# A change to a kernel

A Trainium2 kernel in Tile. Each change is traced through the code before it is run; then its result is given, and at the end why.

## The inputs

From the reference program:

~~~python
D_MODEL = 1024
BATCH = 1
SEQ = 512
DEPTH = 2
N_HEADS = 4
HEAD_DIM = 64
BR_WIDTH = N_HEADS * HEAD_DIM
N_BRANCH = 5
N_MEM = 256
ROPE_THETA = 10000.0
EPS = 1e-6
Q_BLOCK = 128
DSA_TOPK_MAX = 256
IDX_HEADS = 4
IDX_DIM = 32
KV_LATENT = 128
NSA_KV_DIM = 64
CMP_LEN = 32
CMP_STRIDE = 16
CMP_HIDDEN = 128
SLC_BLOCK = 64
SLC_TOPN = 16
WINDOW = 512
FORCE_SCORE = 1e4
N_IN = sum(n for _, n in IN_LAYOUT)
kernel_name = 'gated_parallel_hybrid_trunk'
_drawn_inputs = setup_inputs
def setup_inputs(seed: int = 0) -> dict:
    key = jax.random.key(seed)
    ks = jax.random.split(key, 24)
    f32 = jnp.float32
    def nrm(k, shape, fan_in):
        return jax.random.normal(k, shape, f32) * fan_in ** -0.5
    def gain(k, shape):
        return 1.0 + 0.02 * jax.random.normal(k, shape, f32)
    return {
        'x': jax.random.normal(ks[0], (BATCH, SEQ, D_MODEL), f32),
        'mem': jax.random.normal(ks[1], (BATCH, N_MEM, D_MODEL), f32),
        'positions': jnp.broadcast_to(jnp.arange(SEQ, dtype=jnp.int32), (BATCH, SEQ)),
        'norm_g': gain(ks[2], (DEPTH, D_MODEL)),
        'w_in': nrm(ks[3], (DEPTH, D_MODEL, N_IN), D_MODEL),
        'kv_norm': gain(ks[4], (DEPTH, KV_LATENT)),
        'w_uk': nrm(ks[5], (DEPTH, KV_LATENT, BR_WIDTH), KV_LATENT),
        'w_uv': nrm(ks[6], (DEPTH, KV_LATENT, BR_WIDTH), KV_LATENT),
        'fox_bias': jnp.linspace(1.0, 4.0, N_HEADS, dtype=f32)[None, :] + 0.1 * jax.random.normal(ks[7], (DEPTH, N_HEADS), f32),
        'nsa_pe_k': 0.1 * jax.random.normal(ks[8], (DEPTH, CMP_LEN, NSA_KV_DIM), f32),
        'nsa_pe_v': 0.1 * jax.random.normal(ks[9], (DEPTH, CMP_LEN, NSA_KV_DIM), f32),
        'nsa_wc1_k': nrm(ks[10], (DEPTH, CMP_LEN * NSA_KV_DIM, CMP_HIDDEN), CMP_LEN * NSA_KV_DIM),
        'nsa_wc2_k': nrm(ks[11], (DEPTH, CMP_HIDDEN, NSA_KV_DIM), CMP_HIDDEN),
        'nsa_wc1_v': nrm(ks[12], (DEPTH, CMP_LEN * NSA_KV_DIM, CMP_HIDDEN), CMP_LEN * NSA_KV_DIM),
        'nsa_wc2_v': nrm(ks[13], (DEPTH, CMP_HIDDEN, NSA_KV_DIM), CMP_HIDDEN),
        'mem_norm': gain(ks[14], (DEPTH, D_MODEL)),
        'w_mem_kv': nrm(ks[15], (DEPTH, D_MODEL, 2 * BR_WIDTH), D_MODEL),
        'w_branch': nrm(ks[16], (DEPTH, N_BRANCH, BR_WIDTH, D_MODEL), BR_WIDTH),
        'w_out': nrm(ks[17], (DEPTH, D_MODEL, D_MODEL), D_MODEL),
        'final_norm': gain(ks[18], (D_MODEL,)),
    }
def setup_inputs(seed=0):
    import zlib
    import numpy as np
    out = dict(_drawn_inputs(seed))
    spreads = {}
    factors = {'norm_g': 3.679,
     'kv_norm': 8.0,
     'nsa_pe_k': 8.0,
     'nsa_pe_v': 4.06,
     'mem_norm': 8.0,
     'final_norm': 2.911}
    for name, (base, spread) in spreads.items():
        noise = np.random.default_rng([zlib.crc32(name.encode()), seed]).standard_normal(out[name].shape)
        drawn = base * np.exp(spread * noise) if base else spread * noise
        out[name] = jnp.asarray(drawn.astype(out[name].dtype))
    for name, factor in factors.items():
        out[name] = (out[name] * factor).astype(out[name].dtype)
    return out
~~~

## The kernel

This version passes the check below. Parts that the changes do not touch are left out, as marked.

~~~python
from contextlib import ExitStack, nullcontext
from types import SimpleNamespace
import numpy as np
import concourse.bass as bass
import concourse.tile as tile
from concourse import mybir
from concourse._compat import with_exitstack
F32 = mybir.dt.float32
F32R = mybir.dt.float32r
BF16 = mybir.dt.bfloat16
I32 = mybir.dt.int32
AF = mybir.ActivationFunctionType
OP = mybir.AluOpType
AX = mybir.AxisListType
PSUM = bass.MemoryType.PSUM
L = 2
D = 1024
T = 512
KT = 8
NB = 4
NM = 256
# ... lines 22 to 28 stand in the diff
    ('sb_q', 256), ('sb_k', 256), ('sb_v', 256), ('sb_z', 256),
    ('nsa_q', 256), ('nsa_kc', 64), ('nsa_vc', 64), ('nsa_ks', 64), ('nsa_vs', 64),
    ('nsa_kw', 64), ('nsa_vw', 64), ('nsa_g', 12), ('nsa_z', 256),
    ('mem_q', 256), ('mem_z', 256), ('merge', 5120),
)
OFF = {}
_o = 0
# ... lines 36 to 39 left out
def _tiles():
# ... lines 41 to 44 left out
    v2 = -np.ones(128, int)
    v2[0:64] = c('nsa_vc', a(64))
    v2[64:96] = c('idx_k', a(32))
    v2[IDX_W:IDX_W + 4] = c('idx_w', a(4))
    v2[GATES:GATES + 12] = c('nsa_g', a(12))
    v2[FOXF:FOXF + 4] = c('fox_f', a(4))
    t['v2'] = v2
    t['iq'] = c('idx_q', a(128))
# ... lines 53 to 61 left out
    for p in range(2):
        for n in ('sb_q', 'sb_k', 'sb_v', 'fox_q', 'fox_k', 'fox_v', 'mem_q', 'dsa_q', 'nsa_q', 'dsa_z', 'fox_z', 'sb_z', 'nsa_z', 'mem_z'):
# ... lines 64 to 83 left out
V_NG, V_MG, V_KV, V_FB, V_PK, V_PV, V_L = 0, 8, 16, 17, 18, 34, 50
# ... lines 85 to 87 left out
def _layout(x, mem, positions, norm_g, w_in, kv_norm, w_uk, w_uv, fox_bias, nsa_pe_k, nsa_pe_v,
# ... lines 89 to 152 left out
    cb = np.zeros((128, 1024), f)
# ... lines 154 to 169 left out
def trunk(ctx: ExitStack, tc: tile.TileContext, xt, memt, pos, wall, small, vec, ca, cb, out, dbg=None):
    nc = tc.nc
    dep_info = mybir.DependencyInfo(mybir.DependencyClass.NoSync, mybir.DependencyReason.DATA)
    def after(ins, *earlier):
        for e in earlier:
            if e is not None:
                tc.add_manual_dep(ins.ins, e.ins.name, dep_info, reason="issue order")
    def pool(name, bufs=1, **kw):
        return ctx.enter_context(tc.tile_pool(name=name, bufs=bufs, **kw))
    const = pool("const")
    big = pool("big")
    wts = pool("wts")
    st = pool("st", bufs=NST)
    wk = pool("wk")
    sm = pool("sm", bufs=2)
    ps = pool("ps", space=PSUM)
    dr = pool("dr", space=bass.MemoryType.DRAM)
    def slot(name, dt=F32, shape=(128, 512)):
        return st.tile(list(shape), dt, name=name, tag="st")
    def bank(name, tag, shape=(128, 512)):
        return ps.tile(list(shape), F32, name=name, tag=tag, bufs={"pj": 3, "S": 2, "T": 3}[tag])
    posi = slot("posi", I32)
    nc.sync.dma_start(posi, bass.AP(tensor=pos.tensor, offset=pos.offset, ap=[[0, 128], [1, T]]))
    VEC = const.tile([128, V_N], F32, name="VEC")
    nc.sync.dma_start(VEC, vec)
    xs = big.tile([128, KT, T], F32, name="x0", tag="xa")
    for k in range(KT):
        nc.sync.dma_start(xs[:, k], xt[:, k])
    CA = const.tile([128, 896], F32, name="CA")
# ... lines 199 to 201 left out
    tri = CA[:, 512:640]
    cmpM = CA[:, 640:768]
    perm = CA[:, 768:896]
    def vcol(c, n=1):
        return VEC[:, c:c + n]
    ones1 = const.tile([128, 1], F32, name="ones1")
    nc.vector.memset(ones1, 1.0)
    identb = const.tile([128, 128], BF16, name="identb")
# ... lines 210 to 226 stand in the diff
        mm(out_, whi, rhi, start, False)
        mm(out_, whi, rlo, False, False)
        return mm(out_, wlo, rhi, False, stop)
    def split(raw, hi, lo, scale=None):
        if scale is None:
            nc.scalar.activation(hi, raw, AF.Copy)
            nc.vector.tensor_sub(lo, raw, hi.bitcast(F32))
        else:
            nc.scalar.activation(hi, raw, AF.Copy, scale=scale)
            nc.vector.scalar_tensor_tensor(lo, raw, scale, hi.bitcast(F32), op0=OP.mult, op1=OP.subtract)
    def load(l, key, half):
        with early():
            r = wts.tile([128, 1024], F32, name="wraw", tag="raw", bufs=2)
            nc.sync.dma_start(r, wall[l, CH[key], :, 1024 * half:1024 * half + 1024])
        return r
    def wload(l, key, half):
        r = load(l, key, half)
        with early():
            hi = wts.tile([128, 1024], F32R, name="whi", tag="whi", bufs=3)
            lo = wts.tile([128, 1024], F32R, name="wlo", tag="wlo", bufs=3)
            split(r, hi, lo)
# ... lines 248 to 250 left out
        return tc.high_priority(offset=prio[0]) if prio[0] else nullcontext()
    def rsqrt4(ss, n, cols):
        v = sm.tile([128, 4], F32, name="rs_v")[:, :cols]
        nc.vector.tensor_scalar(v, ss, 1.0 / n, EPS, op0=OP.mult, op1=OP.add)
# ... lines 255 to 257 left out
        nc.vector.tensor_scalar(b, a, -1.0, 1597463007.0, op0=OP.mult, op1=OP.add)
        y = b.bitcast(F32)
        for _ in range(3):
            t1 = sm.tile([128, 4], F32, name="rs_t")[:, :cols]
            nc.vector.scalar_tensor_tensor(t1, y, -0.5, y, op0=OP.mult, op1=OP.mult)
# ... lines 263 to 296 left out
    def rotary_tables():
# ... lines 298 to 318 left out
            o = const.tile([128, T], F32, name=name) if name[-1] == "Q" else slot(name)
# ... lines 320 to 323 left out
        tabs.tabI = dr.tile([128, 2, T], F32, name="tabI")
# ... lines 325 to 328 left out
        tabs.cosQ = table(V_INV, 0.25, "cosQ", None)
        yield
        tabs.sinQ = table(V_INV, 0.0, "sinQ", V_SGN)
        yield
    def memory_rows():
        rmem = const.tile([128, NM], F32, name="rmem")
# ... lines 335 to 341 left out
    def lnexp(*a, **k):
        i = nc.scalar.activation(*a, **k)
        after(i, state["set"])
        state["ln"].append(i)
        return i
# ... lines 347 to 351 left out
    def ln_phase():
        s1 = nc.scalar.preload_act_table_set("natural_log_exp_and_others")
        after(s1, *state["tanh"])
        state.update(tanh=[], ln=[], set=s1, set2=None, lnphase=True)
    def tanh_phase():
        s2 = nc.scalar.preload_act_table_set("exp_and_others")
        after(s2, *state["ln"])
        state.update(set2=s2, lnphase=False)
# ... lines 360 to 365 left out
        tanh(o, x, AF.Tanh, scale=0.5)
# ... lines 367 to 398 left out
    def q_stack(r, scale=0.125):
        res = []
        for a, b in ((lower, upper), (upper, lower)):
            s = slot("Qs", F32R)
            nc.scalar.activation(s[a], r[a], AF.Copy, scale=scale)
            low(s[b], r[a], s[a], scale)
            res.append(s)
        return res
    def k_stack(r, outs, kl):
        for s, a, b in ((outs[0], lower, upper), (outs[1], upper, lower)):
            nc.scalar.activation(s[a], r[a], AF.Copy)
            nc.scalar.activation(s[b], r[a], AF.Copy)
            low(kl[a], r[a], s[a], None)
# ... lines 412 to 420 left out
    def hl(raw, scale=None, n=T):
# ... lines 422 to 425 left out
    def qk(out_, Q, Ks, Kl, e, qs, ks, stop=True):
# ... lines 427 to 431 left out
        whi, wlo = w
# ... lines 433 to 450 left out
    def evac(o, i):
        cnt[0] += 1
        if cnt[0] % 2:
            nc.scalar.activation(o, i, AF.Copy)
        else:
            nc.vector.tensor_copy(o, i)
    def softmax_p(S, n, mask, sums):
        P = wk.tile([128, T], F32, name="P", tag="P", bufs=3)[:, :n]
        nm = sm.tile([128, 1], F32, name="nm", bufs=6)
        nc.vector.tensor_tensor_reduce(P, S, mask, -1.0, 3e38, OP.add, OP.min, nm)
        nc.scalar.activation(P, P, AF.Exp, bias=nm, scale=-1.0, accum_out=sums)
# ... lines 462 to 466 left out
        o = wk.tile([128, T], F32, name="PT", tag="PT", bufs=3)[:, :128 * nblk]
# ... lines 468 to 475 left out
    def causal_block(i, heads, sums, mask, V, res):
        n = 128 * (i + 1)
        Y, last = None, {}
        for h in range(4):
            S = bank("S", "S")
            heads(h, i, S[:, :max(n, 256)], slice(128 * i, 128 * i + 128), slice(0, max(n, 256)))
            P = softmax_p(S[:, :n], n, mask, sums[:, h:h + 1])
            PT = transposed(P, i + 1)
            if Y is None:
                Y = bank("Y", "T", (128, 2, 128))
# ... lines 486 to 502 left out
        for pr in range(2):
# ... lines 504 to 508 left out
    def y_tiles():
        a = wk.tile([128, 2, T], F32R, name="yhi", tag="yhi", bufs=2)
        b = wk.tile([128, 2, T], F32R, name="ylo", tag="ylo", bufs=2)
        return a, b
    def yt(name, bufs=2):
# ... lines 514 to 522 left out
    tabs = SimpleNamespace()
    def run(gen):
        for _ in gen:
            pass
    def weave(*gens):
        live = [[0.0, 1.0 / n, k, g] for k, (g, n) in enumerate(gens)]
        while live:
            w = min(live, key=lambda x: (x[0], x[2]))
            w[0] += w[1]
            if next(w[3], "end") == "end":
                live.remove(w)
    def chain(*gens):
        for g in gens:
            yield from g
    def layer(l, xs, ssq):
        vo = l * V_L
        lv = SimpleNamespace()
        def norm():
            lv.wsm = wk.tile([128, 704], F32, name="wsm", tag="wsm", bufs=1)
            nc.sync.dma_start(lv.wsm, small[l])
            rb = rows_sb(rowb(rsqrt4(ssq, D, 4), 4), T, "rb")
            h_hi = big.tile([128, KT, T], F32R, name="h_hi", tag="hhi")
            h_lo = big.tile([128, KT, T], F32R, name="h_lo", tag="hlo")
            for k in range(KT):
                hr = slot("hr")
                nc.vector.scalar_tensor_tensor(hr, xs[:, k], vcol(vo + V_NG + k), rb, op0=OP.mult, op1=OP.mult)
                split(hr, h_hi[:, k], h_lo[:, k])
            lv.hh = (h_hi, h_lo)
        def pj(key, half=0):
            return proj(wload(l, key, half), lv.hh)
        def silu2(key, res):
            Z = wk.tile([128, 2, T], F32, name="Z", tag="Z", bufs=2)
            res.append(Z)
            for p in range(2):
                z = pj((key, 0), p)
                gated(Z[:, p], z, z)
                yield
        def merge(b, Yhl, first=False, last=False):
            for half in range(2):
                wb = wload(l, f'wb{b}', half)
                for m in range(4 * half, 4 * half + 4):
                    gp = pj(('merge', b, 2 * (m // 2)), m % 2)
                    G = wk.tile([128, T], F32, name="G", tag="G", bufs=3)
                    gc, gop = gate(G, gp)
                    p = bank("pj", "pj")
                    for k in range(2):
                        c = slice(512 * k + 128 * (m % 4), 512 * k + 128 * (m % 4) + 128)
                        mm3(p, wb[0][:, c], wb[1][:, c], Yhl[0][:, k], Yhl[1][:, k], k == 0, k == 1)
                    acc = lv.acc[:, m]
                    if first:
                        nc.vector.scalar_tensor_tensor(acc, G, gc, p, op0=gop, op1=OP.mult)
                    else:
                        pr = wk.tile([128, T], F32, name="prod", tag="prod", bufs=2)
                        nc.vector.scalar_tensor_tensor(pr, G, gc, p, op0=gop, op1=OP.mult)
                        nc.vector.tensor_add(acc, acc, pr)
                    if last:
                        g = slot("g_hi", F32R), slot("g_lo", F32R)
                        split(acc, *g)
# ... lines 581 to 589 stand in the diff
                nc.tensor.transpose(pt[:, 32 * i:32 * i + 32], lv.v2[fr, 128 * i:128 * i + 128], ident[fr, fr])
            nc.vector.tensor_copy(lv.smt, pt[:, :128].rearrange("p (i c) -> p i c", c=32))
# ... lines 592 to 624 stand in the diff
            nc.vector.tensor_scalar(u[fr], lv.v2[fr], VEC[fr, vo + V_FB:vo + V_FB + 1], None, op0=OP.add)
            fe = slot("fe")
            nc.scalar.activation(fe[fr], u[fr], AF.Abs)
            lnexp(fe[fr], fe[fr], AF.Exp, scale=-1.0)
            lnexp(fe[fr], fe[fr], AF.Ln, bias=ones1[fr])
            nc.vector.scalar_tensor_tensor(u[fr], u[fr], 0.0, fe[fr], op0=OP.min, op1=OP.subtract)
            nc.vector.memset(fe[fr], 1.0)
            nc.vector.tensor_tensor_scan(lv.v2[fr], fe[fr], u[fr], 0.0, OP.mult, OP.add)
        def forget_rows():
# ... lines 634 to 639 stand in the diff
                mm(p, sel[fr, 128 * k:128 * k + 128], chi[fr], True, False)
                mm(p, sel[fr, 128 * k + 128:128 * k + 256], clo[fr], False, True)
# ... lines 642 to 664 stand in the diff
                    m8 = sm.tile([128, 8], F32, name="m8", bufs=4)
                    nc.vector.max(m8, lv.work[i])
                    nc.vector.match_replace(lv.work[i], m8, lv.work[i], REPL)
                    yield
            for i in range(1, NB):
# ... lines 670 to 742 stand in the diff
            nc.scalar.activation(ck, p, AF.Copy)
            csq = slot("csq")
            nc.scalar.activation(csq, ck, AF.Square)
            yield
            y = rsqrt4(sumsq([csq], 4), 128, 4)
            lv.QA, lv.KA, lv.KlA = [], [], []
            for pr in range(2):
                lv.QA += q_stack(rope(pj(('dsa_q', 0), pr)))
                yield
# ... lines 752 to 757 stand in the diff
            for pr in range(2):
                p = bank("pj", "pj")
                c = slice(128 * pr, 128 * pr + 128)
                mm3(p, uhi[:, c], ulo[:, c], ch, cl, True, True)
                kk = [slot("Ks", F32R) for _ in range(3)]
                k_stack(rope(p), kk, kk[2])
                lv.KA += kk[:2]
                lv.KlA.append(kk[2])
            lv.VA = wk.tile([128, NB, 256], F32, name="VA", tag="v", bufs=1)
            for t in range(NB):
                p = bank("pj", "pj")[:, :256]
                ts = slice(128 * t, 128 * t + 128)
                mm(p, ch[:, ts], uhi[:, 256:], True, False)
                mm(p, cl[:, ts], uhi[:, 256:], False, False)
                mm(p, ch[:, ts], ulo[:, 256:], False, True)
                evac(lv.VA[:, t], p)
            yield
        def dsa_attn():
            lv.YA = y_tiles()
            for i in range(NB):
                sums = sm.tile([128, 4], F32, name="sumsA", bufs=3)
                res = []
                yield from causal_block(i, lambda h, i_, o, qs, ks: qk(o, lv.QA[h], lv.KA[h], lv.KlA[h // 2], h % 2, qs, ks), sums,
                                        lv.sel_mask[i], lambda h, j: lv.VA[:, j, 64 * h:64 * h + 64], res)
                gated_y(i, res[0], inv_sums(sums, 4), lv.ZA[0], lv.YA)
            if dbg is not None:
                dump(nc, dbg, l, 0, lv.YA)
        def nsa_proj():
            kr = rope(pj('k1'))
            yield
            XK = slot("XK")
            XV = slot("XV")
            for X, src in ((XK, kr), (XV, lv.v2)):
                nc.scalar.activation(X[0:64], src[0:64], AF.Copy)
                nc.scalar.activation(X[64:128, 0:T - 1], src[0:64, 1:T], AF.Copy)
            lv.KS = shared_k(kr, upper)
# ... lines 794 to 820 left out
            qr = [rope(pj(('nsa_q', 0)))]
# ... lines 822 to 835 left out
            for pr in range(2):
                kb = sm.tile([128, 4, 32], F32, name=f"kcb{pr}", bufs=1)
                nc.vector.scalar_tensor_tensor(kb, kp[:, None, :].to_broadcast([128, 4, 32]), 0.125,
                                               vcol(V_BD + 4 + 4 * pr, 4)[:, :, None].to_broadcast([128, 4, 32]), op0=OP.mult, op1=OP.mult)
                kcb.append(kb.rearrange("p a b -> p (a b)"))
            vp = bank("vcp", "T")[:, :64]
            mm(vp, hT[:, 32:160], lv.wsm[:, 640:704], True, True)
            vcb = sm.tile([128, 4, 64], F32, name="vcb", bufs=1)
            nc.vector.tensor_mul(vcb, vp[:, None, :].to_broadcast([128, 4, 64]), vcol(V_BD, 4)[:, :, None].to_broadcast([128, 4, 64]))
            Sc = bank("Sc", "S")
            for pr in range(2):
                mm(Sc, kcb[pr], qr[pr], pr == 0, pr == 1)
            ST = slot("ST")
            evac(ST, Sc)
            yield
            Sp = bank("Sp", "S", (128, NB, 4, 32))
            for i in range(NB):
                nc.tensor.transpose(Sp[:, i], ST[:, 128 * i:128 * i + 128], ident)
            lc = slot("lc", shape=(128, NB, 4, 32))
            nc.vector.tensor_add(lc, Sp, cmpM.rearrange("p (i n) -> p i n", n=32)[:, :, None, :].to_broadcast([128, NB, 4, 32]))
# ... lines 856 to 860 left out
            nc.scalar.activation(lcf, lcf, AF.Exp)
            csum = sm.tile([128, 16], F32, name="csum", bufs=1)
            nc.vector.tensor_reduce(csum, lcf, AX.X, OP.add)
            rc = inv_sums(csum, 16)
            lv.gt = sm.tile([128, NB, 12], F32, name="gt", bufs=1)
            gc, gop = gate(lv.gt, lv.smt[:, :, GATES - 96:GATES - 84])
            nc.vector.tensor_scalar(lv.gt, lv.gt, gc, 0.5, op0=gop, op1=OP.mult)
            rg = sm.tile([128, NB, 4], F32, name="rg", bufs=1)
            nc.vector.tensor_mul(rg, rc.rearrange("p (i h) -> p i h", h=4), lv.gt[:, :, 0:4])
            nc.vector.tensor_mul(lcf, lcf, rg.rearrange("p i h -> p (i h)")[:, :, None].to_broadcast([128, 16, 32]))
            yield
            pc_ = bank("pcT", "T")
            for i in range(NB):
# ... lines 874 to 885 stand in the diff
            for i in range(NB):
                parts = []
                for b, (Kk, vo_) in enumerate(((lv.KS, 0), (lv.KW, 64))):
                    sums = sm.tile([128, 4], F32, name="sumsD", bufs=4)
                    res = []
                    yield from causal_block(i, lambda h, i_, o, qs, ks: qk(o, lv.QD[h], Kk[0], Kk[1], h % 2, qs, ks), sums,
                                            MB[:, 384 - 128 * i:], lambda h, j: lv.VSW[:, 128 * j + vo_:128 * j + vo_ + 64], res)
                    rows = head_rows(inv_sums(sums, 4), lv.gt[:, i, 4 + 4 * b:8 + 4 * b])
                    rs_ = yt("rs_", 1)
                    nc.scalar.activation(rs_, rows, AF.Copy)
# ... lines 896 to 905 stand in the diff
            if dbg is not None:
# ... lines 907 to 913 stand in the diff
        def fox_s(h, i, o, qs, ks):
            qk(o, lv.QB[h], lv.KB[h], lv.KlB[h // 2], h % 2, qs, ks, stop=False)
            mm(o, lv.FE[0][32 * h:32 * h + 4, qs], lv.FE[1][32 * h:32 * h + 4, ks], False, True)
        def fox_attn():
            lv.YB = y_tiles()
            for i in range(NB):
                sums = sm.tile([128, 4], F32, name="sumsB", bufs=3)
                res = []
                yield from causal_block(i, fox_s, sums, MB[:, 384 - 128 * i:], lambda h, j: lv.VB[:, j, 64 * h:64 * h + 64], res)
                gated_y(i, res[0], inv_sums(sums, 4), lv.ZB[0], lv.YB)
# ... lines 924 to 944 stand in the diff
            for pr in range(2):
                p = proj(wload(l, 'memk', pr), mh, NM)
                ke = slot("KE", F32R, (128, 2, NM))
                k_stack(p, (ke[:, 0], ke[:, 1]), KlE[:, pr])
                lv.KE += [ke[:, 0], ke[:, 1]]
                yield
            lv.VE = slot("VE", shape=(128, 2, 256))
            yield from proj_tok(l, 'memv', mh, 2, lv.VE)
        def memq_proj():
            lv.QE = []
            for pr in range(2):
                lv.QE += q_stack(pj(('mem_q', 0), pr))
                yield
        def mem_attn():
            lv.YE = y_tiles()
            for i in range(NB):
                sums = sm.tile([128, 4], F32, name="sumsE", bufs=3)
                Y = None
                qs = slice(128 * i, 128 * i + 128)
                last = {}
                for pr in range(2):
                    P = wk.tile([128, T], F32, name="P", tag="P", bufs=3)
                    for e in range(2):
                        h = 2 * pr + e
                        S = bank("S", "S")[:, :NM]
                        qk(S, lv.QE[h], lv.KE[h], lv.KlE[pr], e, qs, slice(0, NM))
                        nm = sm.tile([128, 1], F32, name="nm", bufs=6)
                        nc.vector.tensor_reduce(nm, S, AX.X, OP.max, negate=True)
                        nc.scalar.activation(P[:, NM * e:NM * e + NM], S, AF.Exp, bias=nm, accum_out=sums[:, h:h + 1])
                    PT = transposed(P, 4)
                    if Y is None:
                        Y = bank("Y", "T", (128, 2, 128))
                    for e in range(2):
                        h = 2 * pr + e
                        pv(Y, pr, e, lambda j: lv.VE[:, j, 64 * h:64 * h + 64], PT[:, NM * e:NM * e + NM], 2, last)
                    if pr == 0:
                        yield
                gated_y(i, Y, inv_sums(sums, 4), lv.ZE[0], lv.YE)
                yield
            if dbg is not None:
                dump(nc, dbg, l, 4, lv.YE)
        def out_proj():
            class Rows:
                def __init__(self, part):
                    self.part = part
                def __getitem__(self, key):
                    return lv.g[key[1]][self.part]
            gg = (Rows(0), Rows(1))
            xn = big.tile([128, KT, T], F32, name="xn", tag="xa")
            def tiles():
                for m in range(KT):
                    xo = slot("xo")
                    nc.sync.dma_start(xo, (xt if l == 0 else xspill)[:, m])
                    p = proj(wload(l, f'wo{m // 2}', m % 2), gg)
                    nc.vector.scalar_tensor_tensor(xn[:, m], p, 0.25, xo, op0=OP.mult, op1=OP.add)
                    if l + 1 < L:
                        nc.sync.dma_start(xspill[:, m], xn[:, m])
# ... lines 1002 to 1037 stand in the diff
        for _ in range(n):
            yield next(gen)
    def lazy(f):
        yield from f()
    tabg = rotary_tables()
    ssq = sumsq([squares([xs[:, k] for k in range(KT)])], 4)
    run(take(tabg, 2))
    for l in range(L):
        xs, ssq = layer(l, xs, ssq)
    rb = rows_sb(rowb(rsqrt4(ssq, D, 4), 4), T, "rb")
    for k in range(KT):
        o = slot("o")
        nc.vector.scalar_tensor_tensor(o, xs[:, k], vcol(V_FIN + k), rb, op0=OP.mult, op1=OP.mult)
# ... lines 1051 to 1054 left out
_INS = ['xt', 'memt', 'pos', 'wall', 'small', 'vec', 'ca', 'cb']
def kernel(**inputs):
    import concourse.bacc as _bacc
    from concourse.bass_utils import run_bass_kernel_spmd as _run
# ... lines 1059 to 1061 left out
    for name in _INS:
        a = laid[name]
        arrays[f"in_{name}_dram"] = a
        args.append(nc.dram_tensor(f"in_{name}_dram", a.shape, mybir.dt.from_np(a.dtype), kind="ExternalInput").ap())
    o = nc.dram_tensor("out_0_dram", (128, KT, T), F32, kind="ExternalOutput").ap()
# ... lines 1067 to 1071 left out
~~~

## The check

Each version is built for the chip and then run in the instruction-level simulator with its race detector on. The run must end, and the outputs must be finite and agree with the reference within bounds. A version can fail by a data race, a semaphore race, a deadlock, NaN or inf, wrong values, a read of memory that it has not written, or a refusal by the build. The simulator fills memory that was never written with NaN and refuses most reads of bytes that still belong to an earlier tile. Tile gives a tile its slot at its first write; tiles of one tag take their slots in the order in which the code first writes them, while other ready work may be reordered; a deadlock over slots is found when the kernel is built. The race detector takes semaphore waits and drains, with what follows from them, as order. Queue order serves between TensorE's matmuls and transposes, except in the row-tile case below; on another engine it does not order a compute instruction's write after an earlier compute instruction's read, whatever the distance. It also counts as data races, when nothing orders them, two engines on one PSUM bank and 32-partition quadrant, reads included; two matmuls from different row tiles of one tiling mode into one bank and quadrant; and two Pool instructions in which different Q7 cores both read or both write the same 16 partitions, the cores being counted from each operand's start partition. A wait on an engine's compute instruction covers its earlier compute instructions. Most reads of SBUF or PSUM bytes last written under another tensor's name are refused, padding included.

## Change 1, to the kernel above

~~~diff
--- before.py
+++ after.py
@@ -22,7 +22,7 @@
 EPS = 1e-6
 NEG = -1e30
 REPL = -3e38
-NST = 21
+NST = 23
 IN_LAYOUT = (
     ('dsa_q', 256), ('dsa_ckv', 128), ('idx_q', 128), ('idx_k', 32), ('idx_w', 4), ('dsa_z', 256),
     ('fox_q', 256), ('fox_k', 256), ('fox_v', 256), ('fox_f', 4), ('fox_z', 256),
@@ -210,17 +210,13 @@
     sbm = const.tile([128, 256], BF16, name="sbm")
     ntri = const.tile([128, 128], F32R, name="ntri")
     nones = const.tile([128, 128], F32R, name="nones")
-    sel = const.tile([128, 512], F32R, name="sel")
     def cast_constants():
         cbs = st.tile([128, 512], F32, name="cbs", tag="st")
         nc.sync.dma_start(cbs, cb[:, 0:512])
-        cbt = st.tile([128, 512], F32, name="cbt", tag="st")
-        nc.sync.dma_start(cbt, cb[:, 512:1024])
         nc.scalar.activation(identb, ident, AF.Copy)
         nc.scalar.activation(sbm, cbs[:, 0:256], AF.Copy)
         nc.scalar.activation(ntri, cbs[:, 256:384], AF.Copy)
         nc.scalar.activation(nones, cbs[:, 384:512], AF.Copy)
-        nc.scalar.activation(sel, cbt, AF.Copy)
     def mm(out_, lhsT, rhs, start, stop, **kw):
         return nc.tensor.matmul(out_, lhsT, rhs, start=start, stop=stop, **kw)
     def mm3(out_, whi, wlo, rhi, rlo, start, stop):
@@ -581,9 +577,16 @@
                         lv.g.append(g)
                     yield
         def small_proj():
+            cosI = slot("cosI")
+            sinI = slot("sinI")
+            nc.sync.dma_start(cosI, tabs.tabI[:, 0])
+            nc.sync.dma_start(sinI, tabs.tabI[:, 1])
             p = pj('v2')
             lv.v2 = slot("v2")
             nc.scalar.activation(lv.v2, p, AF.Copy)
+            yield
+            iq = slot("iq")
+            nc.scalar.activation(iq, pj('v2', 1), AF.Copy)
             lv.smt = sm.tile([128, NB, 32], F32, name="smt", bufs=1)
             pt = bank("smt_p", "T")
             for i in range(NB):
@@ -592,33 +595,43 @@
             lv.wI = sm.tile([128, NB, 4], F32, name="wI", bufs=1)
             nc.vector.tensor_scalar(lv.wI, lv.smt[:, :, IDX_W - 96:IDX_W - 92], float(np.float32(32 ** -0.5 * 4 ** -0.5)), None,
                                     op0=OP.mult)
-            cosI = slot("cosI")
-            sinI = slot("sinI")
-            nc.sync.dma_start(cosI, tabs.tabI[:, 0])
-            nc.sync.dma_start(sinI, tabs.tabI[:, 1])
             r = slice(64, 96)
             kr = rope_index(lv.v2, r, cosI, sinI)
-            lv.Ki = slot("Ki", F32R)
+            forget_gates()
+            yield
+            Ki = slot("Ki", F32R)
             for c in (0, 32):
-                nc.scalar.activation(lv.Ki[c:c + 32], kr[r], AF.Copy)
+                nc.scalar.activation(Ki[c:c + 32], kr[r], AF.Copy)
             khi = slot("khi", F32R)
             nc.scalar.activation(khi[r], kr[r], AF.Copy)
             for c in (64, 96):
-                nc.vector.tensor_sub(lv.Ki[c:c + 32], kr[r], f32(khi[r]))
-            p = pj('v2', 1)
-            iq = slot("iq")
-            nc.scalar.activation(iq, p, AF.Copy)
+                nc.vector.tensor_sub(Ki[c:c + 32], kr[r], f32(khi[r]))
             qr = rope_index(iq, slice(0, 128), cosI, sinI)
             qhi = slot("qhi", F32R)
             nc.scalar.activation(qhi, qr, AF.Copy)
-            lv.Qi = []
+            yield
+            a = {i: wk.tile([128, 128 * (i + 1)], F32, name=f"score{i}", tag=f"score{i}", bufs=1) for i in range(1, NB)}
             for h in range(4):
-                s = slot("Qi", F32R)
+                Qi = slot("Qi", F32R)
                 r = slice(32 * h, 32 * h + 32)
                 for c in (0, 64):
-                    nc.scalar.activation(s[c:c + 32], qr[r], AF.Copy)
-                    nc.vector.tensor_sub(s[c + 32:c + 64], qr[r], f32(qhi[r]))
-                lv.Qi.append(s)
+                    nc.scalar.activation(Qi[c:c + 32], qr[r], AF.Copy)
+                    nc.vector.tensor_sub(Qi[c + 32:c + 64], qr[r], f32(qhi[r]))
+                for i in range(1, NB):
+                    n = 128 * (i + 1)
+                    S = bank("S", "S")[:, :n]
+                    mm(S, Qi[:, 128 * i:128 * i + 128], Ki[:, 0:n], True, True)
+                    if h == 0:
+                        nc.vector.tensor_scalar(a[i], S, 0.0, lv.wI[:, i, 0:1], op0=OP.max, op1=OP.mult)
+                    else:
+                        R = wk.tile([128, T], F32, name="R", tag="P", bufs=3)[:, :n]
+                        nc.scalar.activation(R, S, AF.Relu)
+                        nc.vector.scalar_tensor_tensor(a[i], R, lv.wI[:, i, h:h + 1], a[i], op0=OP.mult, op1=OP.add)
+                yield
+            for i in range(1, NB):
+                nc.vector.tensor_add(a[i][:, 128 * i:], a[i][:, 128 * i:], tri)
+            lv.work = a
+            lv.sel_mask = [tri]
         fr = slice(96, 128)
         def forget_gates():
             u = slot("fu")
@@ -634,6 +647,10 @@
             chi = slot("chi", F32R)
             clo = slot("clo", F32R)
             split(lv.v2[fr], chi[fr], clo[fr])
+            cbt = slot("cbt")
+            nc.sync.dma_start(cbt[fr], cb[fr, 512:1024])
+            sel = slot("sel", F32R)
+            nc.scalar.activation(sel[fr], cbt[fr], AF.Copy)
             lv.FE = []
             for k, oc in ((0, V_OQ), (2, V_OK)):
                 p = bank("fox_e", "pj")
@@ -642,23 +659,6 @@
                 e_ = slot("FE", F32R)
                 nc.vector.tensor_scalar(e_, p, vcol(oc), None, op0=OP.add)
                 lv.FE.append(e_)
-        def index_scores():
-            lv.sel_mask = [tri]
-            lv.work = {}
-            for i in range(1, NB):
-                n = 128 * (i + 1)
-                a = wk.tile([128, n], F32, name=f"score{i}", tag=f"score{i}", bufs=1)
-                for h in range(4):
-                    S = bank("S", "S")[:, :n]
-                    mm(S, lv.Qi[h][:, 128 * i:128 * i + 128], lv.Ki[:, 0:n], True, True)
-                    if h == 0:
-                        nc.vector.tensor_scalar(a, S, 0.0, lv.wI[:, i, 0:1], op0=OP.max, op1=OP.mult)
-                    else:
-                        R = wk.tile([128, T], F32, name="R", tag="P", bufs=3)[:, :n]
-                        nc.scalar.activation(R, S, AF.Relu)
-                        nc.vector.scalar_tensor_tensor(a, R, lv.wI[:, i, h:h + 1], a, op0=OP.mult, op1=OP.add)
-                nc.vector.tensor_add(a[:, 128 * i:], a[:, 128 * i:], tri)
-                lv.work[i] = a
         def topk():
             for r in range(16):
                 for i in range(1, NB):
@@ -670,73 +670,67 @@
                 nc.vector.tensor_scalar(lv.work[i], lv.work[i], -2e38, NEG, op0=OP.is_ge, op1=OP.mult)
                 lv.sel_mask.append(lv.work[i])
                 yield
-        def qk_proj(qkey, kkey, Q, K, Kl, rot=False):
-            for pr in range(2):
-                Q += q_stack(pj((qkey, pr)))
-                yield
-                p = pj((qkey, pr), 1)
-                kk = [slot("Ks", F32R) for _ in range(3)]
-                k_stack(p, kk, kk[2])
-                K += kk[:2]
-                Kl.append(kk[2])
-                yield
-        def sb_proj():
-            lv.QC, lv.KC, lv.KlC = [], [], []
-            yield from qk_proj('sb_q', 'sb_k', lv.QC, lv.KC, lv.KlC)
+        def qk_pair(qkey, pr, Q, K, Kl):
+            Q += q_stack(pj((qkey, pr)))
+            yield
+            p = pj((qkey, pr), 1)
+            kk = [slot("Ks", F32R) for _ in range(3)]
+            k_stack(p, kk, kk[2])
+            K += kk[:2]
+            Kl.append(kk[2])
+            yield
+        def sb_pair(pr):
+            yield from qk_pair('sb_q', pr, lv.QC, lv.KC, lv.KlC)
+        def sb_v():
             lv.VC = wk.tile([128, NB, 256], F32, name="VC", tag="v", bufs=1)
             yield from proj_tok(l, 'sb_v', lv.hh, NB, lv.VC)
-        def sb_attn():
+        def sb_attn(pr):
             SPW = [512, 384, 256, 256]
-            sp = [[slot(f"sp{j}", F32R) for _ in range(2)] for j in range(3)]
-            SP = [[sp[min(j, 2)][s][:, 256 * (j == 3):256 * (j == 3) + SPW[j]] for s in range(2)] for j in range(4)]
-            for s in range(2):
-                nc.vector.memset(f32(SP[3][s][:, 0:128]), 0.0)
-            lv.yC = []
-            for pr in range(2):
-                Yraw = slot("yC")
-                Y = None
-                for e in range(2):
-                    h = 2 * pr + e
-                    r = slice(64 * e, 64 * e + 64)
-                    for j in (3, 2, 1, 0):
-                        n = SPW[j]
-                        q0 = T - n
-                        w = T - 128 * j
-                        z = bank("sbz", "S" if j % 2 else "T")[:, :n]
-                        ks = slice(128 * j, 128 * j + 128)
-                        mm(z, lv.KC[h][:, ks], lv.QC[h][:, q0:], True, False)
-                        mm(z, lv.KlC[pr][r, ks], lv.QC[h][r, q0:], False, False)
-                        mw = n - w + 128
-                        mm(z[:, :mw], identb, sbm[:, 256 - mw:], False, True)
-                        zw = z[:, n - w:]
-                        t = wk.tile([128, T], F32, name="sp_t", tag="P", bufs=3)[:, :w]
-                        nc.scalar.activation(t, zw, AF.Abs)
-                        lnexp(t, t, AF.Exp, scale=-1.0)
-                        lnexp(t, t, AF.Ln, bias=ones1)
-                        nc.vector.scalar_tensor_tensor(t, zw, 0.0, t, op0=OP.max, op1=OP.add)
-                        shi, slo = (x[:, n - w:] for x in SP[j])
-                        nc.vector.tensor_copy(shi, t)
-                        nc.vector.tensor_sub(slo, t, f32(shi))
-                        for jj in range(3, j - 1, -1):
-                            nn = SPW[jj]
-                            lhs = ntri if jj == j else nones
-                            for s in range(2):
-                                mm(z[:, n - nn:], lhs, SP[jj][s], False, jj == j and s == 1,
-                                   skip_group_check=True)
-                        a = wk.tile([128, T], F32, name="sb_a", tag="PT", bufs=3)[:, :w]
-                        lnexp(a, zw, AF.Exp)
-                        if Y is None:
-                            Y = bank("Yc", "T")
-                        mm(Y[64 * e:64 * e + 64, 128 * j:], lv.VC[:, j, 64 * h:64 * h + 64], a, j == 3, j == 0, skip_group_check=True)
-                        yield
-                evac(Yraw, Y)
-                lv.yC.append(Yraw)
-        def sb_out():
-            lv.YC = y_tiles()
-            for pr in range(2):
-                nc.vector.tensor_mul(lv.yC[pr], lv.yC[pr], lv.ZC[0][:, pr])
-                split(lv.yC[pr], lv.YC[0][:, pr], lv.YC[1][:, pr])
-                yield
+            if pr == 0:
+                sp = big.tile([128, 6, T], F32R, name="sp", tag="xa")
+                lv.SP = [[sp[:, 2 * min(j, 2) + s, 256 * (j == 3):256 * (j == 3) + SPW[j]] for s in range(2)] for j in range(4)]
+                for s in range(2):
+                    nc.vector.memset(f32(lv.SP[3][s][:, 0:128]), 0.0)
+                lv.YC = y_tiles()
+            SP = lv.SP
+            Y = None
+            for e in range(2):
+                h = 2 * pr + e
+                r = slice(64 * e, 64 * e + 64)
+                for j in (3, 2, 1, 0):
+                    n = SPW[j]
+                    q0 = T - n
+                    w = T - 128 * j
+                    z = bank("sbz", "S" if j % 2 else "T")[:, :n]
+                    ks = slice(128 * j, 128 * j + 128)
+                    mm(z, lv.KC[h][:, ks], lv.QC[h][:, q0:], True, False)
+                    mm(z, lv.KlC[pr][r, ks], lv.QC[h][r, q0:], False, False)
+                    mw = n - w + 128
+                    mm(z[:, :mw], identb, sbm[:, 256 - mw:], False, True)
+                    zw = z[:, n - w:]
+                    t = wk.tile([128, T], F32, name="sp_t", tag="P", bufs=3)[:, :w]
+                    nc.scalar.activation(t, zw, AF.Abs)
+                    lnexp(t, t, AF.Exp, scale=-1.0)
+                    lnexp(t, t, AF.Ln, bias=ones1)
+                    nc.vector.scalar_tensor_tensor(t, zw, 0.0, t, op0=OP.max, op1=OP.add)
+                    shi, slo = (x[:, n - w:] for x in SP[j])
+                    nc.vector.tensor_copy(shi, t)
+                    nc.vector.tensor_sub(slo, t, f32(shi))
+                    for jj in range(3, j - 1, -1):
+                        nn = SPW[jj]
+                        lhs = ntri if jj == j else nones
+                        for s in range(2):
+                            mm(z[:, n - nn:], lhs, SP[jj][s], False, jj == j and s == 1,
+                               skip_group_check=True)
+                    a = wk.tile([128, T], F32, name="sb_a", tag="PT", bufs=3)[:, :w]
+                    lnexp(a, zw, AF.Exp)
+                    if Y is None:
+                        Y = bank("Yc", "T")
+                    mm(Y[64 * e:64 * e + 64, 128 * j:], lv.VC[:, j, 64 * h:64 * h + 64], a, j == 3, j == 0, skip_group_check=True)
+                    yield
+            y = slot("yC")
+            nc.vector.tensor_mul(y, Y, lv.ZC[0][:, pr])
+            split(y, lv.YC[0][:, pr], lv.YC[1][:, pr])
         def dsa_proj():
             p = pj('ckv')
             ck = slot("ck")
@@ -752,6 +746,7 @@
             rows = rowb(y, 4)
             nc.vector.scalar_tensor_tensor(ck, ck, vcol(vo + V_KV), rows, op0=OP.mult, op1=OP.mult)
             ch, cl = hl(ck)
+            yield
             uhi = wts.tile([128, 512], F32R, name="uhi", tag="whi", bufs=3)
             ulo = wts.tile([128, 512], F32R, name="ulo", tag="wlo", bufs=3)
             split(lv.wsm[:, 0:512], uhi, ulo)
@@ -874,12 +869,7 @@
                 nc.tensor.transpose(pc_[:, 128 * i:128 * i + 128], lc[:, i].rearrange("p h n -> p (h n)"), ident)
             PC = slot("PC")
             evac(PC, pc_)
-            lv.OC = [slot("OC"), slot("OC")]
-            vcf = vcb.rearrange("p h d -> p (h d)")
-            for pr in range(2):
-                o_ = bank("oc", "T")
-                mm(o_, vcf[:, 128 * pr:128 * pr + 128], PC, True, True)
-                evac(lv.OC[pr], o_)
+            lv.PC, lv.vcb = PC, vcb.rearrange("p h d -> p (h d)")
             yield
         def nsa_attn():
             lv.YD = y_tiles()
@@ -896,10 +886,12 @@
                     o_ = yt("od")
                     nc.vector.tensor_mul(o_, res[0], rs_)
                     parts.append(o_)
+                c = slice(128 * i, 128 * i + 128)
+                oc = bank("oc", "T", (128, 2, 128))
+                for pr in range(2):
+                    mm(oc[:, pr], lv.vcb[:, 128 * pr:128 * pr + 128], lv.PC[:, c], True, True)
                 nc.vector.tensor_add(parts[0], parts[0], parts[1])
-                c = slice(128 * i, 128 * i + 128)
-                for pr in range(2):
-                    nc.vector.tensor_add(parts[0][:, pr], parts[0][:, pr], lv.OC[pr][:, c])
+                nc.vector.tensor_add(parts[0], parts[0], oc)
                 y = yt("y")
                 nc.vector.tensor_mul(y, parts[0], lv.ZD[0][:, :, c])
                 finish_y(y, i, lv.YD)
@@ -907,7 +899,8 @@
                 dump(nc, dbg, l, 3, lv.YD)
         def fox_proj():
             lv.QB, lv.KB, lv.KlB = [], [], []
-            yield from qk_proj('fox_q', 'fox_k', lv.QB, lv.KB, lv.KlB)
+            for pr in range(2):
+                yield from qk_pair('fox_q', pr, lv.QB, lv.KB, lv.KlB)
             lv.VB = wk.tile([128, NB, 256], F32, name="VB", tag="v", bufs=1)
             yield from proj_tok(l, 'fox_v', lv.hh, NB, lv.VB)
             forget_rows()
@@ -924,21 +917,21 @@
             if dbg is not None:
                 dump(nc, dbg, l, 1, lv.YB)
         def mem_proj():
-            mhi = [slot("mhi", F32R, (128, 2, NM)) for _ in range(4)]
-            mlo = [slot("mlo", F32R, (128, 2, NM)) for _ in range(4)]
-            for k in range(KT):
-                if k % 2 == 0:
-                    mx_ = slot("memx", shape=(128, 2, NM))
-                    nc.sync.dma_start(mx_, memt[:, k:k + 2])
-                nc.vector.scalar_tensor_tensor(mx_[:, k % 2], mx_[:, k % 2], vcol(vo + V_MG + k), tabs.rmem, op0=OP.mult, op1=OP.mult)
-                split(mx_[:, k % 2], mhi[k // 2][:, k % 2], mlo[k // 2][:, k % 2])
-            class Pick:
+            m = [y_tiles() for _ in range(2)]
+            mh = [[m[k // 4][c].rearrange("p a (b n) -> p (a b) n", n=NM)[:, k % 4] for k in range(KT)] for c in range(2)]
+            for j in range(2):
+                mx_ = wts.tile([128, 4, NM], F32, name="mraw", tag="raw", bufs=2)
+                nc.sync.dma_start(mx_, memt[:, 4 * j:4 * j + 4])
+                for i in range(4):
+                    k = 4 * j + i
+                    nc.vector.scalar_tensor_tensor(mx_[:, i], mx_[:, i], vcol(vo + V_MG + k), tabs.rmem, op0=OP.mult, op1=OP.mult)
+                    split(mx_[:, i], mh[0][k], mh[1][k])
+            class Rows:
                 def __init__(self, t):
                     self.t = t
                 def __getitem__(self, key):
-                    v = self.t[key[1] // 2][:, key[1] % 2]
-                    return v if len(key) == 2 else v[:, key[2]]
-            mh = (Pick(mhi), Pick(mlo))
+                    return self.t[key[1]] if len(key) == 2 else self.t[key[1]][:, key[2]]
+            mh = [Rows(t) for t in mh]
             lv.KE = []
             KlE = slot("KlE", F32R, (128, 2, NM))
             lv.KlE = [KlE[:, 0], KlE[:, 1]]
@@ -1002,36 +995,30 @@
                     yield xn[:, m]
             return xn, sumsq([squares(tiles())], 4)
         lv.ZA, lv.ZB, lv.ZC, lv.ZD, lv.ZE, lv.g = [], [], [], [], [], []
+        lv.QC, lv.KC, lv.KlC = [], [], []
         prio[0] = 3000 if l else 0
         if l:
             run(mem_proj())
         norm()
         prio[0] = 3000
-        sbp = sb_proj()
         if l == 0:
-            weave((chain(memq_proj(), take(sbp, 2)), 4), (tabg, 2))
+            weave((chain(sb_pair(0), sb_v()), 6), (tabg, 3))
             tabs.rmem = memory_rows()
-        else:
-            run(memq_proj())
-        ln_phase()
-        run(silu2('mem_z', lv.ZE))
-        if l == 0:
             cast_constants()
         else:
-            run(take(sbp, 2))
-        small_proj()
-        if l == 0:
-            run(mem_proj())
-        forget_gates()
-        index_scores()
+            run(chain(sb_pair(0), sb_v()))
+        ln_phase()
+        weave((sb_attn(0), 8), (chain(silu2('sb_z', lv.ZC), small_proj(), sb_pair(1)), 13))
         tk = topk()
+        nsa = nsa_proj()
+        weave((sb_attn(1), 8), (chain(memq_proj(), silu2('mem_z', lv.ZE), mem_proj() if l == 0 else (), take(nsa, 2)), 12 if l == 0 else 6),
+              (take(tk, 10), 12))
+        tanh_phase()
         lv.acc = big.tile([128, KT, T], F32, name="acc", tag="xa")
-        weave((mem_attn(), 8), (sbp, 6))
-        weave((sb_attn(), 16), (chain(merge(4, lv.YE, first=True), dsa_proj(), silu2('dsa_z', lv.ZA)), 14), (tk, 51))
-        tanh_phase()
-        weave((dsa_attn(), 16), (chain(silu2('sb_z', lv.ZC), sb_out(), lazy(lambda: merge(2, lv.YC)), nsa_proj(), silu2('nsa_z', lv.ZD)), 24))
-        weave((nsa_attn(), 32), (chain(merge(0, lv.YA), fox_proj(), silu2('fox_z', lv.ZB)), 18))
-        weave((fox_attn(), 16), (merge(3, lv.YD), 8))
+        weave((mem_attn(), 8), (chain(merge(2, lv.YC, first=True), nsa, silu2('nsa_z', lv.ZD)), 17), (take(tk, 16), 18))
+        weave((nsa_attn(), 32), (chain(merge(4, lv.YE), dsa_proj(), silu2('dsa_z', lv.ZA)), 15), (tk, 29))
+        weave((dsa_attn(), 16), (chain(merge(3, lv.YD), fox_proj(), silu2('fox_z', lv.ZB)), 18))
+        weave((fox_attn(), 16), (merge(0, lv.YA), 8))
         run(merge(1, lv.YB, last=True))
         return out_proj()
     def take(gen, n):
~~~

### Trace

1. The diff in order.
 - `NST` goes from 21 to 23 in tag `st`.
 - `sel` leaves `const`, and `cast_constants` loads only `cb[:, 0:512]`.
 - `small_proj` moves `cosI`, `sinI` and `iq` earlier, calls `forget_gates`, and takes over the index scores (`Qi`, `Ki`, `score{i}`, `S` banks).
 - `forget_rows` loads `cbt[fr]` and casts `sel[fr]`.
 - `index_scores` goes.
 - `qk_proj` is cut into `qk_pair`; `sb_attn(pr)` puts `sp` in tag `xa` and writes `lv.YC` itself.
 - `dsa_proj` gains a yield.
 - `nsa_proj` keeps `lv.PC` and `lv.vcb`; `nsa_attn` computes `oc` per block in a `T` bank.
 - `mem_proj` puts its normalised memory in two `y_tiles()` pairs and its raw rows in tag `raw`.
 - The schedule at the end of `layer` is rewritten.

2. Constants. `sel` is now written only on partitions 96 to 127. Is another row read? The readers are `sel[fr, 128 * k:128 * k + 128]` and `sel[fr, 128 * k + 128:128 * k + 256]`, for k = 0 and 2, so columns 0 to 511 of those same 32 partitions. `cbt[fr]` is filled from `cb[fr, 512:1024]`, 512 columns. Every byte read is written under its own name. `identb`, `sbm`, `ntri` and `nones` are first used in `sb_attn(0)`, after `cast_constants()`.

3. `small_proj`. Does `forget_gates` overwrite rows still needed? The transposes of `lv.v2[fr, ...]` into `pt` precede it in code, and `rope_index(lv.v2, r, ...)` uses rows 64 to 95. `nsa_proj` later reads rows 0 to 63. The scan writes rows 96 to 127 only, and Tile orders it behind the transposes. `fr` is assigned in `layer` before the generator starts. The calls fall after `ln_phase()`, which sets the `state["set"]` that `lnexp` uses. For h = 0 each `a[i]` is written whole (256, 384, 512 columns); h = 1 to 3 add to it; then `tri` goes onto the last 128 columns, as the removed function did. `topk` starts after the first weave, so `lv.work` exists.

4. `sp` in tag `xa` (one buffer, 16 KiB, from `x0`). Size: 6 × 512 × 4 = 12288 bytes. Slices: j = 0 takes rows 0 and 1, 512 columns; j = 1 rows 2 and 3, 384 columns; j = 2 rows 4 and 5, columns 0 to 255; j = 3 the same rows, columns 256 to 511. For j = 3, n = 256 and w = 128, so the copy writes the last 128 columns and the memset the first 128. No column is read unwritten. Order in `xa`: `x0` is last read in `norm`, `sp` in `sb_attn(1)`, then `acc` begins in `merge(2, ..., first=True)`, then `xn`. Each predecessor's readers come earlier in code, so this tag drains.

5. `oc` in `nsa_attn`. Two matmuls with start write columns 0 to 127 and 128 to 255 of one bank. The second start clears written-bits over the bank. Does that hurt the first? The Trainium skill's PSUM page says that only bits are cleared and not data, and neither half accumulates further. `tensor_add(parts[0], parts[0], oc)` has one PSUM input and an SBUF one, which VectorE may take. `vcb` has its own name with one buffer and is rewritten only in the next layer.

6. Tags `yhi` and `ylo`. The quoted lines are `a = wk.tile([128, 2, T], F32R, name="yhi", tag="yhi", bufs=2)` and its twin for `ylo`. Each pair of tags therefore holds two live pairs. In `sb_attn(0)`: `lv.YC = y_tiles()`, and at its end `split(y, lv.YC[0][:, pr], lv.YC[1][:, pr])` with pr = 0 makes the first write. YC takes buffer one during the first weave. Its second half is written by `sb_attn(1)`, and it is read by `merge(2, lv.YC, first=True)`, which stands in the weave after `tanh_phase()`. Can YC be released before that merge? No; all eight output tiles of that merge read `Yhl[0][:, k]`.

7. In layer 0 the second weave runs `mem_proj()`, where `m = [y_tiles() for _ in range(2)]`. First trip, j = 0: k = 0 to 3 write `m[0]`, a view of 2 × 512 as 4 × 256. That is buffer two. Second trip, j = 1: k = 4 writes `m[1]`, which needs a third buffer. Holders: YC until merge 2, and `m[0]` until its last read.

8. Can `m[0]` be released first? Its readers are `proj(wload(l, 'memk', pr), mh, NM)` for pr = 0 and 1 and `proj_tok(l, 'memv', mh, 2, lv.VE)`. Each contracts over eight k, `mh[c][k]` with `m[k // 4]`, so k = 4 to 7 need `m[1]`. The memk product for pr = 0 needs `m[1]` to finish, and pr = 1 still reads `m[0]` after it. `m[0]` cannot be freed before `m[1]` is written.

9. Could merge 2 be taken ahead of the stuck write, since other ready work may be reordered? It needs `wload(l, 'wb2', half)` in `whi`, three buffers, first written in code order. The memk loads for pr = 0 and 1 come earlier in that tag and stay until products needing `m[1]` end. The memv weights follow; the body of `proj_tok` is left out, but 256 output columns over 1024 rows make two 1024-column loads in the printed format. That makes four loads ahead of `wb2`, at least three of them with readers that need `m[1]`, for three buffers. In tag `pj`, too, the earlier memk banks are begun before any bank of merge 2. So merge 2 waits for memory work, `m[1]` waits for merge 2, and the memory work waits for `m[1]`: a cycle.

10. Layer 1 runs `mem_proj` before `norm`, when layer 0's last pair drains with `merge(1, lv.YB, last=True)`, so it fits by itself. That does not help layer 0, whose `mem_proj` is traced first. In the old order the mem rows were in `st` slots, so `y` tags never held three pairs here.

11. Space. Two `st` slots add 4 KiB per partition and removing `sel` gives back 2 KiB; `mraw` is 4096 bytes, the same as `wraw`. The total cannot be formed from the printed lines, and the growth is small.

12. Weighing. The slot cycle over `yhi`/`ylo` in layer 0 follows from printed counts, three live pairs for two buffers, and priority does not open it. Nothing found in steps 2 to 5 comes ahead of it. The expected failure is a deadlock over slots, found when the kernel is built.

Verdict before the run: it deadlocks (chance of passing: 4 in 100).

### Result

The version deadlocked.

~~~text
DeadlockException: Deadlock detected!
Tile wsm_6507 (needed by I-6508, InstDMACopy from kernel.py::538) is waiting for a slot of tag 'wsm' (without tag= or offset=, a tile's tag is its name) of pool 'wk' (bufs=1); all of that tag's slots are held by wsm_161.
Tile yhi_1239 (needed by I-1258, InstActivation from kernel.py::228) is waiting for a slot of tag 'yhi' (without tag= or offset=, a tile's tag is its name) of pool 'wk' (bufs=2); all of that tag's slots are held by yhi_1237, yhi_523.
Tile pj_1432 (needed by I-1433, InstMatmult from kernel.py::221) is waiting for a slot of tag 'pj' (without tag= or offset=, a tile's tag is its name) of pool 'ps' (bufs=3); all of that tag's slots are held by pj_1276, pj_1339, pj_1387.
Tile wraw_1479 (needed by I-1480, InstDMACopy from kernel.py::236) is waiting for a slot of tag 'raw' of pool 'wts' (bufs=2); all of that tag's slots are held by mraw_1255, wraw_1381.
Tile whi_1383 (needed by I-1385, InstActivation from kernel.py::228) is waiting for a slot of tag 'whi' (without tag= or offset=, a tile's tag is its name) of pool 'wts' (bufs=3); all of that tag's slots are held by whi_1272, whi_1335, whi_1377.
If the tiles on a line above must be live at the same time, raise bufs= for their tag or give some of them another tag.
  line 1054, in kernel: with tile.TileContext(nc) as tc:
~~~

## Trying a fix

Steps 6 to 8 found it: yhi_1239 is `m[1]`, refused because `yhi` (bufs=2) is held by yhi_523, which is `lv.YC`, and yhi_1237, which is `m[0]`. Layer 0's memory projection must finish before YC's first write, as layer 1's does.

~~~diff
--- before.py
+++ after.py
@@ -1006,4 +1006,5 @@
             tabs.rmem = memory_rows()
             cast_constants()
+            run(mem_proj())
         else:
             run(chain(sb_pair(0), sb_v()))
@@ -1012,5 +1013,5 @@
         tk = topk()
         nsa = nsa_proj()
-        weave((sb_attn(1), 8), (chain(memq_proj(), silu2('mem_z', lv.ZE), mem_proj() if l == 0 else (), take(nsa, 2)), 12 if l == 0 else 6),
+        weave((sb_attn(1), 8), (chain(memq_proj(), silu2('mem_z', lv.ZE), take(nsa, 2)), 6),
               (take(tk, 10), 12))
         tanh_phase()
~~~

Both memory pairs are now written and read before YC begins, and `tabs.rmem` is ready by then. No bytes are added. KE, KlE and VE hold four `st` slots of 23 through `sb_attn(0)` and `small_proj`, as layer 1 already arranges. The risks left are a later slot cycle, perhaps where `fox_proj` starts VB in tag `v` beside `dsa_attn`, or a race the deadlock hid. A pass is likelier than not. Chance of passing: 74 in 100.

The patched version passed the check.

The run confirms that the build no longer stops and that the version passes in the simulator; it was not run on a chip. The patch cures the fault for the check. It gives up the overlap of layer 0's memory projection with `sb_attn(1)` and holds four `st` slots for longer. `bufs=3` on `yhi` and `ylo` would take 8 KiB more per partition; whether there is room for that was not counted here, and it is untried. The feared cycle over tag `v` did not show.

## Why change 1 failed

The check's text gives the first half of the rule: tiles of one tag are first written in code order. A slot comes free only after its tile's last use. A cycle arises when the last use of every tile that holds a slot waits for the blocked tile, directly or through the slots of other tags. Before the change the memory rows lay in `st` slots, so these tags carried only branch outputs. In the patched order the readers of both memory pairs precede YC's first write in code, so YC waits only on work that can finish.

On a chip. The build stops while the instructions are being ordered, so no program exists and nothing reaches a chip.

The trace in hindsight. The trace's forecast was right, and by the true cause. Steps 6 to 9 decided it. Step 9 did not list the `raw` tag, which the message also shows full. One slip is in the naming: layer 0 has a weave before `ln_phase()`, so the "first weave" of steps 3 and 6 and the "second weave" of step 7 are its second and third. Nothing rests on that count. Steps 8 and 9 leaned on the left-out bodies of `proj` and `proj_tok`; the result agrees with their use there. The patched version differs from the failing one in where layer 0 runs `mem_proj()` and in the step count of the weave it left. Its pass settles that 23 `st` slots and the new `xa` order build.

To carry over. When a change moves temporaries into a tag that other code also fills, count the tiles live at each point of the new schedule, from first write to last reader. If the count exceeds `bufs`, check whether every last reader that would free a slot needs the blocked tile itself or queues in other tags behind the blocked work.
